# A change to a kernel

A Trainium2 kernel in raw Bass for eight cores. Each change is traced through the code before it is run; then its result is given, and at the end why.

## The inputs

From the reference program:

~~~python
D_MODEL = 1024
BATCH = 8
SEQ = 2048
DEPTH = 1
DEC_BATCH = 32
DEC_SEQ = 32
PAST_LEN = 4096
CHUNK = 64
D_CONV = D_MODEL
D_POOL = D_MODEL
CONV_W = 3
POOL_WINDOWS = (2, 4, 8, 16)
N_POOL_GROUPS = len(POOL_WINDOWS)
POOL_GW = D_POOL // N_POOL_GROUPS
POOL_HIST = max(POOL_WINDOWS) - 1
PLE_DIM = 256
N_IN_COLS = 4 * D_CONV + 2 * D_POOL + 2 * D_MODEL
EPS = 1e-6
kernel_name = "gated_conv_pool_streaming_encoder_step"
def setup_inputs(seed: int = 0) -> dict:
    key = jax.random.key(seed)
    ks = jax.random.split(key, 20)
    f32 = jnp.float32
    nrm = lambda k, shape, scale: jax.random.normal(k, shape, f32) * scale
    return {
        "x_prompt": nrm(ks[0], (BATCH, SEQ, D_MODEL), 1.0),
        "x_sample": nrm(ks[1], (DEC_BATCH, DEC_SEQ, D_MODEL), 1.0),
        "p_prompt": nrm(ks[2], (DEPTH, BATCH, SEQ, PLE_DIM), 1.0),
        "p_sample": nrm(ks[3], (DEPTH, DEC_BATCH, DEC_SEQ, PLE_DIM), 1.0),
        "cache_conv": nrm(ks[4], (DEPTH, DEC_BATCH, CONV_W - 1, D_CONV), 1.0),
        "state_pool": nrm(ks[5], (DEPTH, DEC_BATCH, POOL_HIST, D_POOL), 1.0),
        "g_pre": 1.0 + nrm(ks[6], (DEPTH, D_MODEL), 0.05),
        "w_in": nrm(ks[7], (DEPTH, D_MODEL, N_IN_COLS), D_MODEL ** -0.5),
        "conv_w": nrm(ks[8], (DEPTH, CONV_W, D_CONV), CONV_W ** -0.5),
        "conv_b": nrm(ks[9], (DEPTH, D_CONV), 0.02),
        "w_grp": nrm(ks[10], (DEPTH, N_POOL_GROUPS, POOL_GW, POOL_GW), POOL_GW ** -0.5),
        "pool_scale": 1.0 + nrm(ks[11], (DEPTH, D_POOL), 0.05),
        "w_a_out": nrm(ks[12], (DEPTH, D_CONV, D_MODEL), D_CONV ** -0.5),
        "w_b_out": nrm(ks[13], (DEPTH, D_POOL, D_MODEL), D_POOL ** -0.5),
        "w_o": nrm(ks[14], (DEPTH, D_MODEL, D_MODEL), D_MODEL ** -0.5),
        "g_post": 1.0 + nrm(ks[15], (DEPTH, D_MODEL), 0.05),
        "w_ple": nrm(ks[16], (DEPTH, PLE_DIM, D_MODEL), PLE_DIM ** -0.5),
        "w_pgate": nrm(ks[17], (DEPTH, D_MODEL, D_MODEL), D_MODEL ** -0.5),
    }
~~~

## The kernel

This version passes the check below. Parts that the changes do not touch are left out, as marked.

~~~python
from contextlib import ExitStack
import numpy as np
import concourse.bass as bass
import concourse.mybir as mybir
from concourse.bass_utils import run_bass_kernel_spmd
F32 = mybir.dt.float32
BF16 = mybir.dt.bfloat16
AF = mybir.ActivationFunctionType
ALU = mybir.AluOpType
ENGS = ('pe', 'act', 'dve', 'pool', 'sp')
N_CORES = 8
D = 1024
EPS = 1e-6
WINS = (2, 4, 8, 16)
S_XA, S_BA, S_CA, S_ZA, S_XB, S_ZB, S_GA, S_GB = range(8)
SECS = (S_XA, S_CA, S_BA, S_ZA, S_ZB)
LAT = 0.12
DMA_RATE = ((0.0, 0.36), (4.4, 0.20), (7.0, 0.33), (46.0, 0.30))
DMA_LEAD = 1.3
SW_LEAD = 2.3
DMA_START = 2.6
DMA_TAIL = 0.7
MM = 0.2157
def dma_rate(t):
    return [r for t0, r in DMA_RATE if t0 <= t + 1e-9][-1]
def mm_us(n):
    return n / 2400.0 + 0.0025
def act_us(n, ptrs=0):
    return 0.19 + n / 1200.0 + 0.09 * ptrs
def dve_us(n):
    return 0.16 + n / 960.0
def chain_us(n):
    return 0.31 + n / 960.0
def pool_us(n):
    return 0.25 + n * 0.00205
class Region:
    __slots__ = ('name', 'lastw', 'since')
    def __init__(self, name):
        self.name = name
        self.lastw = []
        self.since = []
class Slot:
    __slots__ = ('ap', 'gate', 'owner', 'past', 'name')
    def __init__(self, ap, name, gate=()):
        self.ap = ap
        self.name = name
        self.gate = list(gate)
        self.owner = None
        self.past = []
class Buf:
    __slots__ = ('pools', 'slot', 'left', 'every', 'reg')
    def __init__(self, pools, name):
        self.pools = pools
        self.slot = None
        self.left = 0
        self.every = []
        self.reg = Region(name)
    @property
    def ap(self):
        return self.slot.ap
class Op:
    __slots__ = ('eng', 'emit', 'dur', 'key', 'deps', 'opens', 'bufs', 'dma', 'sem', 'users', 'missing',
                 'ready', 'done', 'at', 'clk', 'know', 'waits', 'tag', 'seq', 'hold', 'out')
class Plan:
    def __init__(self):
        self.all = []
        self.now = 0.0
        self.seqs = {}
        self.filler = None
        self.filler_until = 0.0
    def op(self, eng, emit, dur, key, ins=(), outs=(), opens=(), dma=None, sem=None, after=(), tag='', seq=None, hold=0.0, out=False):
        o = Op()
        o.eng, o.emit, o.dur, o.key, o.dma, o.sem, o.tag = eng, emit, dur, key, dma, sem, tag
        o.opens = list(opens)
        o.users, o.missing, o.ready, o.done, o.at = [], 0, 0.0, None, None
        o.clk, o.know, o.waits = None, None, None
        o.hold = hold
        o.out = out
        o.seq = None
# ... lines 80 to 123 left out
        def arrive(o):
            ready[o.eng].append(o)
            ready[o.eng].sort(key=lambda z: z.key)
# ... lines 127 to 197 left out
        def ring_next():
            heads = [r for r in rings.values() if r and r[0][0] <= dma_t + 1e-9]
            nxt = [r[0][0] for r in rings.values() if r and r[0][0] > dma_t + 1e-9]
            if heads:
                rate = dma_rate(dma_t) / len(heads)
                return min([dma_t + r[0][1] / rate for r in heads] + nxt + [t0 for t0, _ in DMA_RATE if t0 > dma_t + 1e-9])
            return min(nxt) if nxt else None
# ... lines 205 to 257 left out
        every.sort(key=lambda o: (o.at, pos[id(o)]))
# ... lines 259 to 287 left out
    def out_sems(self):
        last = {}
        for o in self.order['sp']:
            if o.out:
                last[o.sem] = o.at
        return sorted(last, key=last.get)
    def emit_all(self, nc, stack):
        sems = {c: stack.enter_context(nc.semaphore("s_" + c)) for c in self.cnt}
        block = stack.enter_context(nc.Block())
        names = {'pe': 'tensor', 'act': 'scalar', 'dve': 'vector', 'pool': 'gpsimd', 'sp': 'sync'}
        for eng in ENGS:
            def body(e, eng=eng):
                for o in self.order[eng]:
                    for c, v in o.waits:
                        e.wait_ge(sems[c], v)
                    sem = sems[o.clk[0]]
                    inc = 16 if o.dma is not None else 1
                    o.emit(e, lambda ins, sem=sem, inc=inc: ins.then_inc(sem, inc))
                if eng == 'sp':
                    for c in self.out_sems():
                        e.wait_ge(sems[c], self.cnt[c])
# ... lines 309 to 312 left out
def build_program():
    nc = bass.Bass("TRN2", target_bir_lowering=False)
    def din(name, shape):
        return nc.dram_tensor(name, shape, F32, kind="ExternalInput").ap()
    def dout(name, shape):
        return nc.dram_tensor(name, shape, F32, kind="ExternalOutput").ap()
# ... lines 319 to 322 left out
    g_pre = din("g_pre", [1, D])
# ... lines 324 to 334 left out
    wfold = nc.dram_tensor("wfold", [8 * 128, D], BF16, kind="Internal").ap()
    P = Plan()
    OP = P.op
    st = ExitStack()
    with st:
        def sb(name, shape, dt):
            return st.enter_context(nc.sbuf_tensor(name, shape, dt))
        def pool(name, n, shape, dt):
            return [Slot(sb(f"{name}{i}", shape, dt), f"{name}{i}") for i in range(n)]
        ident_b = sb("ident_b", [128, 128], BF16)
# ... lines 345 to 351 left out
        invcnt = sb("invcnt", [128, 4, 16], F32)
# ... lines 353 to 370 left out
        def f32slots(t, n, name, gate=()):
            v = t[:].bitcast(F32)
            return [Slot(v[:, i * 1024:(i + 1) * 1024], f"{name}{i}", gate) for i in range(n)]
        banks = [Slot(st.enter_context(nc.psum_tensor(f"ps{b}", [128, 512], F32)), f"ps{b}") for b in range(8)]
        p_w = [Slot(sb(f"w{i}", [128, 8, 128], BF16), f"w{i}") for i in range(6)]
        mview = mT_[:].rearrange("p (n k c) -> p n k c", n=9, k=8)
        p_wm = [Slot(mview[:, i, :, :], f"wm{i}") for i in range(9)]
        p_wh = []
        p_hq = [Slot(t[:, jj, 0:1024], f"hq{n}{jj}") for n, t in enumerate((vT, qT)) for jj in (6, 7)]
# ... lines 380 to 388 left out
        p_hb = pool("hb", 3, [128, D], BF16)
        p_x1T = pool("x1T", 2, [128, 8, 128], BF16)
        p_pT = pool("pT", 4, [128, 2, 128], BF16)
        R = {}
        def res(name):
            if name not in R:
                R[name] = Region(name)
            return R[name]
        def bank():
            return Buf([banks], "bank")
        idf = Buf([p_s], "idf")
        def f_idf(e, d):
            d(e.memset(idf.ap[:, 0:128], 1.0))
        OP('pool', f_idf, 0.2, -30.9, opens=[idf], tag='idf')
        def f_idf2(e, d):
            d(e.affine_select(out=idf.ap[:, 128:256], in_=idf.ap[:, 0:128], pattern=[[-1, 128]],
                              compare_op=ALU.is_equal, fill=0.0, base=0, channel_multiplier=1))
        OP('pool', f_idf2, 0.3, -30.8, ins=[idf], outs=[idf], tag='idf2')
        OP('dve', lambda e, d: d(e.tensor_copy(out=ident_b[:], in_=idf.ap[:, 128:256])), 0.3, -49.0, ins=[idf], outs=[res("ident")], tag='ident')
        OP('dve', lambda e, d: d(e.memset(ones[0:1, :], 1.0)), 0.1, -47.0, outs=[res("ones")], tag='ones')
        def f_c(e, d):
            e.memset(epsc[:], EPS)
            d(e.memset(mhalf[:], -0.5))
        OP('dve', f_c, 0.2, -49.5, outs=[res("consts")], tag='consts')
        OP('dve', lambda e, d: d(e.memset(stats[:], 0.0)), 0.3, -48.0, outs=[res("stats0")], tag='stats')
        OP('act', lambda e, d: d(e.activation(out=stats[:, 16, 7:8], in_=mhalf[:, 0:1], func=AF.Silu)), 1.6, -40.0,
           ins=[res("consts"), res("stats0")], outs=[res("warm_act")], tag='act0')
        grow = vT_[:].bitcast(F32)[:, 0:1024]
        r_vreg = res("vT_reg")
        wb = bank()
        def warm(n):
            def f(e, d):
                ins = None
                for _ in range(n):
                    ins = e.matmul(wb.ap[:, 0:128], lhsT=ident_b[:], rhs=ident_b[:], start=True, stop=True)
                d(ins)
            return f
        P.filler_dep = OP('pe', warm(4), 0.45, -35.0, ins=[res("ident")], opens=[wb], tag='warm')
        P.filler, P.filler_buf, P.filler_until = warm(4), wb, 12.5
        halves = []
        for half in range(2):
            info = Blk()
            info.half = half
            info.blocks = []
            for b in range(2 if half == 0 else 3):
                k = Blk()
                k.half, k.b = half, b
                k.samp = b == 2
                k.N = 128 if k.samp else 512
                k.rel = b * 512
                k.tok = 2048 if k.samp else half * 1024 + b * 512
                k.tiles = []
                for t in range(k.N // 128):
                    tl = Blk()
                    tl.blk = k
                    tl.rel = k.rel + t * 128
                    tl.row = k.tok + t * 128
                    tl.gi = tl.row // 128
                    k.tiles.append(tl)
                info.blocks.append(k)
            info.tiles = [t for k in info.blocks for t in k.tiles]
            halves.append(info)
        H1, H2 = halves
        def hreg(tl):
            return res(f"h_{tl.gi}")
        def areg(name, j, k):
            return res(f"{name}_{j}_{k.half}_{k.b}")
        T0 = 11.0
        PU = 6 * 8 * MM
        SU = 6 * 8 * mm_us(128)
        T_P1 = [T0, 0.0]
        T_P2 = [T0 + 16 * PU + 4 * 1.8, 0.0]
        T_P1[1] = T_P2[0] + 16 * 4 * 8 * MM
        P3U = 2 * 8 * MM * 2 + 4 * MM
        T_P2[1] = T_P1[1] + 8 * (2 * PU + SU) + 8 * P3U + 8 * 0.4
        T_P3 = T_P2[1] + 8 * 4 * 8 * (2 * MM + mm_us(128))
        norm_ops = []
        early_tr = []
        def norm(tl, key, key_load, pe_tr, load_after=(), hbs=None, hold=0.0, loaded=None, ev='dve'):
            gi = tl.gi
            half = tl.blk.half
            hb = Buf(hbs or [p_hb], f"hb{gi}")
            pk = -60.0 + gi if gi < 8 else key + 0.3
            if loaded is not None:
                x, o = loaded
            else:
                x = Buf([p_x], f"x{gi}")
                o = OP('sp', lambda e, d: d(e.dma_start(out=x.ap, in_=xd[tl.row:tl.row + 128, :])), 0.42, key_load, opens=[x], dma=0.524,
                       after=load_after, tag=f'ldx{gi}', seq='x' if gi < 8 else None)
            tl.load = o
            OP('act', lambda e, d: d(e.activation(out=hb.ap[:], in_=x.ap, func=AF.Square, accum_out=stats[:, gi, 0:1])), 1.25, key + 0.1, hold=hold,
               ins=[x, res("stats0")], outs=[res(f"st0_{gi}")], opens=[hb], tag=f'sq{gi}')
            OP('act', lambda e, d: d(e.activation(out=stats[:, gi, 1:2], in_=stats[:, gi, 0:1], func=AF.Identity, bias=epsc[:, 0:1], scale=1.0 / D)),
               0.39, key + 0.2, ins=[res(f"st0_{gi}"), res("consts")], outs=[res(f"st1_{gi}")], tag=f'ms{gi}')
            tl.pow = OP('pool', lambda e, d: d(e.tensor_tensor(out=stats[:, gi, 2:3], in0=stats[:, gi, 1:2], in1=mhalf[:, 0:1], op=ALU.pow)),
               0.57, pk, ins=[res(f"st1_{gi}"), res("consts")], outs=[res(f"st2_{gi}")], tag=f'pow{gi}')
            cols = ((0, 512), (512, 1024)) if gi == 0 else ((0, 1024),)
            for c0, c1 in cols:
                o = OP('dve', lambda e, d, c0=c0, c1=c1: d(e.scalar_tensor_tensor(
                    out=hb.ap[:, c0:c1], in0=x.ap[:, c0:c1], scalar=stats[:, gi, 2:3],
                    in1=gbc[:, c0:c1], op0=ALU.mult, op1=ALU.mult)),
                    dve_us(c1 - c0), key + 0.4 + 0.0001 * c0, ins=[x, res(f"st2_{gi}")] + [res(f"gbc{h}") for h in range(c0 // 512, c1 // 512)], outs=[hb], tag=f'hb{gi}')
                norm_ops.append(o)
            hv = hT[half]
            if pe_tr:
                tb = bank()
                def f_tr(e, d):
                    ins = None
                    bv = tb.ap[:].bitcast(BF16)
                    for k in range(8):
                        ins = e.transpose(out=bv[:, k * 128:(k + 1) * 128], in_=hb.ap[:, k * 128:(k + 1) * 128], identity=ident_b[:])
                    d(ins)
                o = OP('pe', f_tr, 0.6, key + 0.5, ins=[hb, res("ident")], opens=[tb], tag=f'tr{gi}')
                tl.done_r = hreg(tl)
                if ev == 'act':
                    OP('act', lambda e, d: d(e.copy(out=hv[:, :, tl.rel:tl.rel + 128], in_=tb.ap[:].bitcast(BF16).rearrange("p (k c) -> p k c", k=8))),
                       0.9, key + 0.6, ins=[tb], outs=[hreg(tl)], tag=f'ev{gi}')
                else:
                    OP('dve', lambda e, d: d(e.tensor_copy(out=hv[:, :, tl.rel:tl.rel + 128], in_=tb.ap[:].bitcast(BF16).rearrange("p (k c) -> p k c", k=8))),
                       0.7, key + 0.6, ins=[tb], outs=[hreg(tl)], tag=f'ev{gi}')
                if hbs is not None:
                    early_tr.append(o)
            else:
                o = OP('sp', lambda e, d: d(e.dma_start_transpose(out=hv[:, :, tl.rel:tl.rel + 128], in_=hb.ap[:])), 1.7, key + 0.5,
                       ins=[hb], outs=[hreg(tl)], dma=0.45, sem=f"htr{gi % 4}", tag=f'dtr{gi}')
                if hbs is not None:
                    early_tr.append(o)
        def blkw(t, b):
            return t[b * 128:(b + 1) * 128, :].rearrange("p (k c) -> p k c", k=8)
        def load_w(src, key, pools, name, after=(), rd=(), mb=0.524):
            w = Buf(pools, name)
            w_op = OP('pool', lambda e, d: d(e.dma_start(out=w.ap[:], in_=src)), 0.56, key, ins=list(rd), opens=[w], dma=mb, after=after, tag=name, seq='w')
            return w, w_op
        pe_hist = []
        def group(key, bk, N, parts, w, act, ins, opens, tag):
            def f(e, d):
                ins_ = None
                for kk in range(8):
                    ins_ = e.matmul(bk.ap[:, parts[0]:parts[1]], lhsT=w.ap[:, kk, :], rhs=act(kk), start=(kk == 0), stop=(kk == 7))
                d(ins_)
            o = OP('pe', f, 8 * mm_us(N), key, ins=ins, outs=([] if opens else [bk]), opens=([bk] if opens else []), tag=tag)
            pe_hist.append(o)
            return o
        def kview(ap, k):
            if k.samp:
                return ap[:, 0:128].rearrange("p (s c) -> p s c", s=4)
            return ap[:, 0:k.N]
        def tview(t, j, k):
            if k.samp:
                return t[:, j, k.rel:k.rel + 128].rearrange("p (s c) -> p s c", s=4)
            return t[:, j, k.rel:k.rel + k.N]
        def win(ap, k, off, lo, hi):
            if k.samp:
                return ap[:, 0:4 * (off + 32)].rearrange("p (s c) -> p s c", s=4)[:, :, lo:hi]
            return ap[:, lo:hi]
        def p1_groups(j, k, ws, key, tilewise, gs):
            N = k.N
            hv = hT[k.half]
            bks = [bank() for _ in gs]
            gops = []
            if tilewise:
                for n in tilewise:
                    end = min([c for c in tilewise if c > n] + [len(k.tiles)])
                    for i, g in enumerate(gs):
                        c0, c1 = n * 128, end * 128
                        go = group(key + 1.73 * max(i, n) + 0.1 * n + 0.01 * i, bks[i], c1 - c0, (c0, c1), ws[g],
                                   lambda kk, c0=c0, c1=c1: hv[:, kk, k.rel + c0:k.rel + c1], [ws[g]] + [hreg(t) for t in k.tiles[n:end]], n == 0, f'p1t_{j}_{k.rel // 128}_{g}_{n}')
                        gops.append(go)
            else:
                for i, g in enumerate(gs):
                    gops.append(group(key + 8 * mm_us(N) * i, bks[i], N, (0, N), ws[g], lambda kk: hv[:, kk, k.rel:k.rel + N],
                                      [ws[g]] + [hreg(t) for t in k.tiles], True, f'p1_{k.half}_{j}_{k.b}_{g}'))
            return bks, gops
        def p1_conv(j, k, ws, key, tilewise):
            N = k.N
            Es = 32 if k.samp else N
            (b_xa, b_ca, b_ba, b_za), gops = p1_groups(j, k, ws, key, tilewise, (0, 1, 2, 3))
            cw = lambda t: sml[:, j, t:t + 1]
            sm = res("sml")
            g8 = 8 * mm_us(N)
            ke = key + g8
            U = Buf([p_U], "U")
            tu = res(f"tu{j}")
            if k.samp:
                OP('dve', lambda e, d: d(e.tensor_copy(out=win(U.ap, k, 2, 0, 2), in_=hist[:, j, 0:8].rearrange("p (s c) -> p s c", s=4))),
                   0.16, ke, ins=[res("hist")], opens=[U], after=[gops[0]], tag='uin')
            else:
                OP('dve', lambda e, d: d(e.tensor_copy(out=U.ap[:, 0:2], in_=tails[:, j, 0:2])), 0.16, ke, ins=[tu], opens=[U], after=[gops[0]], tag='uin')
            xa = Buf([p_A], "xa")
            OP('act', lambda e, d: d(e.copy(out=kview(xa.ap, k), in_=kview(b_xa.ap, k))), act_us(N), ke + 0.01, ins=[b_xa], opens=[xa], tag='xa')
            OP('dve', lambda e, d: d(e.tensor_tensor(out=win(U.ap, k, 2, 2, 2 + Es), in0=kview(b_ca.ap, k), in1=kview(xa.ap, k), op=ALU.mult)),
               chain_us(N), ke + g8, ins=[b_ca, xa], outs=[U], tag='u')
            if k.samp:
                OP('dve', lambda e, d: d(e.tensor_copy(out=tails[:, j, 2:10].rearrange("p (s c) -> p s c", s=4), in_=win(U.ap, k, 2, 32, 34))),
                   0.2, ke + 6 * g8, ins=[U, res("tsu")], outs=[res(f"tsu{j}")], tag='uout')
            else:
                OP('dve', lambda e, d: d(e.tensor_copy(out=tails[:, j, 0:2], in_=U.ap[:, N:N + 2])), 0.16, ke + g8 + 0.01, ins=[U], outs=[tu], tag='uout')
            c = Buf([p_B], "c")
            cv = lambda: kview(c.ap, k)
            OP('act', lambda e, d: d(e.activation(out=cv(), in_=win(U.ap, k, 2, 2, 2 + Es), func=AF.Identity, bias=cw(3), scale=cw(2))),
               act_us(N, 2), ke + g8 + 0.02, ins=[U, sm], opens=[c], tag='c0')
            OP('dve', lambda e, d: d(e.scalar_tensor_tensor(out=cv(), in0=win(U.ap, k, 2, 1, 1 + Es), scalar=cw(1), in1=cv(), op0=ALU.mult, op1=ALU.add)),
               chain_us(N), ke + g8 + 0.03, ins=[U, sm, c], outs=[c], tag='c1')
            OP('dve', lambda e, d: d(e.scalar_tensor_tensor(out=cv(), in0=win(U.ap, k, 2, 0, Es), scalar=cw(0), in1=cv(), op0=ALU.mult, op1=ALU.add)),
               chain_us(N), ke + g8 + 0.04, ins=[U, sm, c], outs=[c], tag='c2')
            OP('dve', lambda e, d: d(e.tensor_tensor(out=cv(), in0=kview(b_ba.ap, k), in1=cv(), op=ALU.mult)),
               chain_us(N), ke + 2 * g8 + 0.05, ins=[b_ba, c], outs=[c], tag='c3')
            sz = Buf([p_sz], "sz")
            OP('act', lambda e, d: d(e.activation(out=kview(sz.ap, k), in_=kview(b_za.ap, k), func=AF.Silu)), act_us(N), ke + 3 * g8,
               ins=[b_za], opens=[sz], tag='sza')
            OP('dve', lambda e, d: d(e.tensor_tensor(out=tview(vT, j, k), in0=cv(), in1=kview(sz.ap, k), op=ALU.mult)),
               chain_us(N), ke + 3 * g8 + 0.1, ins=[c, sz, r_vreg], outs=[areg("v", j, k)], after=early_tr if j >= 6 and k.half == 0 else (), tag='v')
        def p1_pool(j, k, ws, key):
            N = k.N
            Es = 32 if k.samp else N
            jp = j // 2
            W = WINS[jp]
# ... lines 606 to 608 left out
            X = Buf([p_X], "X")
# ... lines 610 to 615 left out
            E = 16 + Es
# ... lines 617 to 626 left out
                def f(e, d, cur=cur, nxt=nxt, nlo=nlo, w=w):
                    d(e.tensor_tensor(out=win(nxt.ap, k, 16, nlo, E), in0=win(cur.ap, k, 16, nlo, E), in1=win(cur.ap, k, 16, nlo - w, E - w), op=ALU.add))
# ... lines 629 to 632 left out
            if first:
                fx = Buf([p_sg], "fx")
                OP('dve', lambda e, d: d(e.tensor_tensor(out=fx.ap[:, 0:16], in0=sw.ap[:, 16:32], in1=invcnt[:, jp, :], op=ALU.mult)), 0.2,
                   ke + 1.79, ins=[sw, res("invcnt")], opens=[fx], tag='fx')
            OP('dve', lambda e, d: d(e.scalar_tensor_tensor(out=win(sw.ap, k, 16, 16, E), in0=win(sw.ap, k, 16, 16, E), scalar=1.0 / W,
                                                             in1=win(X.ap, k, 16, 16, E), op0=ALU.mult, op1=ALU.subtract)),
# ... lines 639 to 642 left out
            OP('dve', lambda e, d: d(e.scalar_tensor_tensor(out=tview(qT, j, k), in0=win(sw.ap, k, 16, 16, E), scalar=sml[:, j, 4:5], in1=kview(zb.ap, k),
                                                             op0=ALU.mult, op1=ALU.mult)),
               dve_us(N), ke + 1.9, ins=[sw, zb, res("sml")], outs=[areg("q", j, k)], after=early_tr if j >= 6 and k.half == 0 else (), tag='q2')
        def fold(jp, wt, ws, key):
            for c in range(2):
                w = ws[c]
                for hh in range(2):
                    bk = bank()
                    def f(e, d, bk=bk, c=c, hh=hh):
                        ins = None
                        for i in range(4):
                            kk = 4 * hh + i
                            for cb in range(2):
                                ins = e.matmul(bk.ap[:, i * 128:(i + 1) * 128], lhsT=wt[cb].ap[:, kk, :], rhs=wgrp[:, jp, cb, c * 128:(c + 1) * 128],
                                               start=(cb == 0), stop=(cb == 1))
                        d(ins)
                    OP('pe', f, 8 * mm_us(128), key + 0.45 * (2 * c + hh), ins=list(wt) + [res(f"wgrp{jp}")], opens=[bk], tag=f'fold{jp}')
                    OP('act' if hh else 'dve', (lambda e, d, bk=bk, hh=hh, w=w: d(e.copy(out=w.ap[:, 4 * hh:4 * hh + 4, :], in_=bk.ap[:].rearrange("p (k c) -> p k c", k=4)))) if hh else
                       (lambda e, d, bk=bk, hh=hh, w=w: d(e.tensor_copy(out=w.ap[:, 4 * hh:4 * hh + 4, :], in_=bk.ap[:].rearrange("p (k c) -> p k c", k=4)))),
                       act_us(512) if hh else dve_us(512), key - 30.0 + 0.45 * (2 * c + hh), ins=[bk], outs=[w], tag='foldev')
                j = 2 * jp + c
                OP('sp', lambda e, d, w=w, j=j: d(e.dma_start(out=wfold[j * 128:(j + 1) * 128, :].rearrange("p (k c) -> p k c", k=8), in_=w.ap[:])), 0.42, key + 4.0,
                   ins=[w], outs=[res(f"wfold{j}")], dma=0.26, sem=f"stwf{j % 2}", tag=f'stwf{j}')
        def hist_fold(key):
            bk = bank()
            OP('dve', lambda e, d: d(e.tensor_copy(out=hist16[:], in_=hist[:, :, 8:68])), 0.7, key - 1.0, ins=[res("hist")], outs=[res("hist16")], tag='hist16')
            def f(e, d):
                ins = None
                for j in range(8):
                    jp, c = j // 2, j % 2
                    for cb in range(2):
                        ins = e.matmul(bk.ap[:, j * 60:(j + 1) * 60], lhsT=wgrp[:, jp, cb, c * 128:(c + 1) * 128], rhs=hist16[:, 2 * jp + cb, :],
                                       start=(cb == 0), stop=(cb == 1))
                d(ins)
            OP('pe', f, 1.0, key, ins=[res("hist16")] + [res(f"wgrp{g}") for g in range(4)], opens=[bk], tag='histf')
            OP('dve', lambda e, d: d(e.tensor_copy(out=hist[:, :, 8:68], in_=bk.ap[:, 0:480].rearrange("p (j c) -> p j c", j=8))), 0.7, key + 1.0,
               ins=[bk, res("hist16")], outs=[res("histf")], tag='histev')
        def raw_xb(j, w, key):
            bk = bank()
            def f(e, d):
                ins = None
                for kk in range(8):
                    ins = e.matmul(bk.ap[:, 0:75].rearrange("p (s c) -> p s c", s=5), lhsT=w.ap[:, kk, :],
                                   rhs=hT[1][:, kk, 992:1152].rearrange("p (s c) -> p s c", s=5)[:, :, 17:32], start=(kk == 0), stop=(kk == 7))
                d(ins)
            OP('pe', f, 0.42, key, ins=[w] + [hreg(t) for t in H2.tiles[7:]], opens=[bk], tag=f'raw{j}')
            OP('dve', lambda e, d: d(e.tensor_copy(out=tails[:, j, 10:85], in_=bk.ap[:, 0:75])), 0.25, key + 2.0, ins=[bk, res("tsx")], outs=[res(f"tsx{j}")], tag='rawev')
        p2_last = [None]
        def p2_unit(j, k, ws, key, gate_m):
            N = k.N
            others = [kb for kb in halves[k.half].blocks if kb is not k] if (k.half, j) != (1, 7) else []
            hv = hT[k.half]
            g8 = 8 * mm_us(N) + sum(8 * mm_us(kb.N) for kb in others)
            key = key + sum(8 * mm_us(kb.N) * (1 if others else 4) for kb in halves[k.half].blocks[:k.b])
            bks = [bank() for _ in range(4)]
            srcs = [(lambda kk: hv[:, kk, k.rel:k.rel + N], [hreg(t) for t in k.tiles])] * 2 + [
                (lambda kk: vT[:, kk, k.rel:k.rel + N], [areg("v", jj, k) for jj in range(8)]),
                (lambda kk: qT[:, kk, k.rel:k.rel + N], [areg("q", jj, k) for jj in range(8)])]
            for g, (act, rr) in enumerate(srcs):
                o = group(key + g8 * g, bks[g], N, (0, N), ws[g], act, [ws[g]] + rr, True, f'p2_{k.half}_{j}_{k.b}_{g}')
                (k.p2h if g < 2 else k.p2v).append(o)
            ke = key + 8 * mm_us(N)
            tt = []
            for g in range(2):
                t = Buf([p_A if g == 0 else p_B], "t")
                tt.append(t)
                OP('act', lambda e, d, t=t, g=g: d(e.activation(out=t.ap[:, 0:N], in_=bks[g].ap[:, 0:N], func=AF.Tanh, scale=0.5)), act_us(N), ke + g8 * g,
                   ins=[bks[g]], opens=[t], tag='tanh')
            for g in range(2):
                OP('dve', lambda e, d, g=g: d(e.scalar_tensor_tensor(out=tt[g].ap[:, 0:N], in0=tt[g].ap[:, 0:N], scalar=1.0, in1=bks[2 + g].ap[:, 0:N],
                                                                    op0=ALU.add, op1=ALU.mult)),
                   chain_us(N), ke + g8 * (2 + g), ins=[tt[g], bks[2 + g]], outs=[tt[g]], tag='gate')
            OP('pool', lambda e, d: d(e.tensor_tensor(out=mT[:, j, k.rel:k.rel + N], in0=tt[0].ap[:, 0:N], in1=tt[1].ap[:, 0:N], op=ALU.add)),
               pool_us(N), ke + g8 * 3 + 0.8, ins=tt, outs=[areg("m", j, k)], after=gate_m, tag='m')
        def p3_tile(tl, key, bigx, big, step, pe_tr, last):
            gi = tl.gi
            k = tl.blk
            pT = Buf([p_pT], "pT")
            OP('pool', lambda e, d: d(e.dma_start(out=pT.ap[:], in_=pd[gi * 128:(gi + 1) * 128, :].rearrange("p (k c) -> p k c", k=2))), 0.56, key - 8.0,
               opens=[pT], dma=0.13, tag=f'ldp{gi}')
            x = Buf(bigx, "xr")
            OP('sp', lambda e, d: d(e.dma_start(out=x.ap, in_=xd[tl.row:tl.row + 128, :])), 0.42, key - 8.0, opens=[x], dma=0.524, tag=f'ldxr{gi}')
            ob = [bank(), bank()]
            hb = Buf([p_hb], "x1b")
            ow = Buf(big, "ow")
            for h in range(2):
                def f(e, d, h=h):
                    ins = None
                    for kk in range(8):
                        ins = e.matmul(ob[h].ap[:], lhsT=mT[:, kk, tl.rel:tl.rel + 128], rhs=wo[:, kk, h * 512:(h + 1) * 512], start=(kk == 0), stop=(kk == 7))
                    d(ins)
# ... lines 734 to 755 left out
            if pe_tr:
                tb = bank()
                def f_tr(e, d):
                    ins = None
                    bv = tb.ap[:].bitcast(BF16)
                    for kk in range(8):
                        ins = e.transpose(out=bv[:, kk * 128:(kk + 1) * 128], in_=hb.ap[:, kk * 128:(kk + 1) * 128], identity=ident_b[:])
                    d(ins)
                OP('pe', f_tr, 0.6, key - 4.0, ins=[hb, res("ident")], opens=[tb], tag='x1tr')
                OP('dve', lambda e, d: d(e.tensor_copy(out=x1T.ap[:], in_=tb.ap[:].bitcast(BF16).rearrange("p (k c) -> p k c", k=8))), 0.7, key - 4.0,
                   ins=[tb], opens=[x1T], tag='x1ev')
            else:
                OP('sp', lambda e, d: d(e.dma_start_transpose(out=x1T.ap[:], in_=hb.ap[:])), 1.7, key + 5.0, ins=[hb], opens=[x1T], dma=0.45, tag=f'dtx{gi}')
            pieces = ((0, 256), (256, 512), (512, 768), (768, 896), (896, 1024)) if last else ((0, 512), (512, 1024))
            for h, (c0, c1) in enumerate(pieces):
                sl = slice(c0, c1)
                n = c1 - c0
                bg, be = bank(), bank()
                def f_g(e, d, bg=bg, sl=sl, n=n):
                    ins = None
                    for kk in range(8):
                        ins = e.matmul(bg.ap[:, 0:n], lhsT=x1T.ap[:, kk, :], rhs=wpg[:, kk, sl], start=(kk == 0), stop=(kk == 7))
                    d(ins)
                def f_e(e, d, be=be, sl=sl, n=n):
                    ins = None
                    for kk in range(2):
                        ins = e.matmul(be.ap[:, 0:n], lhsT=pT.ap[:, kk, :], rhs=wple[:, kk, sl], start=(kk == 0), stop=(kk == 1))
                    d(ins)
                og = []
                if not last:
                    og.append(OP('pe', f_g, 8 * mm_us(n), key + step + 0.2 + 0.2 * h, ins=[x1T] + [res(f"wpg{m}") for m in range(8)], opens=[bg], tag=f'g{gi}'))
                OP('pe', f_e, 2 * mm_us(n), key + step + 0.3 + 0.2 * h - (3.0 if last else 0.0), ins=[pT, res("wple")], opens=[be], after=og + (x1_ops if last else []), tag=f'e{gi}')
                if last:
                    OP('pe', f_g, 8 * mm_us(n), key + step + 0.2 + 0.2 * h, ins=[x1T] + [res(f"wpg{m}") for m in range(8)], opens=[bg], tag=f'g{gi}')
                sg = Buf([p_sg, p_A] if last else [p_sg], "sg")
                yr = Region("y") if last else owh[h]
                ke = key + step + 2.0 + (1.1 if last else 2.2) * h
                OP('act', lambda e, d, bg=bg, sg=sg, n=n: d(e.activation(out=sg.ap[:, 0:n], in_=bg.ap[:, 0:n], func=AF.Tanh, scale=0.5)), act_us(n), ke, ins=[bg], opens=[sg], tag='sig')
                OP('dve', lambda e, d, be=be, sg=sg, n=n: d(e.scalar_tensor_tensor(out=sg.ap[:, 0:n], in0=sg.ap[:, 0:n], scalar=1.0, in1=be.ap[:, 0:n], op0=ALU.add, op1=ALU.mult)),
                   dve_us(n), ke + 0.5, ins=[be, sg], outs=[sg], tag='eg')
                eng = 'dve' if last else 'pool'
                OP(eng, lambda e, d, sl=sl, sg=sg, n=n: d(e.tensor_tensor(out=ow.ap[:, sl], in0=sg.ap[:, 0:n], in1=ow.ap[:, sl], op=ALU.add)),
                   (dve_us(n) if eng == 'dve' else pool_us(n)), ke + 0.8, ins=[sg, ow, owh[c0 // 512]], outs=[yr], tag='y')
                if last:
                    OP('sp', lambda e, d, sl=sl: d(e.dma_start(out=yd[tl.row:tl.row + 128, sl], in_=ow.ap[:, sl])), 0.42, ke + 1.0,
                       ins=[ow, yr], dma=0.00052 * n, sem=f"st{h}_{gi}", out=True, tag=f'sty{gi}')
            if not last:
                OP('sp', lambda e, d: d(e.dma_start(out=yd[tl.row:tl.row + 128, :], in_=ow.ap)), 0.42, key + step + 5.0, ins=[ow, owh[0], owh[1]], dma=0.524,
                   sem=f"st_{gi % 4}", out=True, tag=f'sty{gi}')
        x0 = Buf([p_x], "x0")
        x0_load = OP('sp', lambda e, d: d(e.dma_start(out=x0.ap, in_=xd[0:128, :])), 0.42, -39.5, opens=[x0], dma=0.524, tag='ldx0', seq='x')
        OP('sp', lambda e, d: d(e.dma_start(out=grow[0:1, :], in_=g_pre[0:1, :])), 0.4, -39.0, outs=[r_vreg], dma=0.02, sem="ld_g", tag='ldg', seq='x')
        gb = [bank(), bank()]
        for h in range(2):
            OP('pe', lambda e, d, h=h: d(e.matmul(gb[h].ap[:], lhsT=ones[0:1, :], rhs=grow[0:1, h * 512:(h + 1) * 512], start=True, stop=True)),
               1.7, -30.0 + h, ins=[res("ones"), r_vreg], opens=[gb[h]], tag='gbc_mm')
            OP('dve', lambda e, d, h=h: d(e.tensor_copy(out=gbc[:, h * 512:(h + 1) * 512], in_=gb[h].ap[:])), dve_us(512), -29.0 + h,
               ins=[gb[h]], outs=[res(f"gbc{h}")], tag='gbc_cp')
        for n, tl in enumerate(H1.tiles[:5]):
            norm(tl, -20.0 + n, -38.0 + n + (1.0 if n else -1.5), True, loaded=(x0, x0_load) if n == 0 else None, ev='act', hbs=[p_hb, p_hq] if n > 2 else None)
        def f_t0(e, d):
            e.memset(ptail[:], 0.0)
            d(e.memset(tails[:], 0.0))
        OP('pool', f_t0, 0.85, -18.0, after=[H1.tiles[1].pow], outs=[res(f"tu{j}") for j in range(8)] + [res(f"tx{j}") for j in range(8)] + [res("tsu"), res("tsx")], tag='tails0')
        def f_inv(e, d):
            ins = None
            for g, W in enumerate(WINS):
                ins = e.memset(invcnt[:, g, W - 1:16], 1.0 / W)
                for t in range(W - 1):
                    ins = e.memset(invcnt[:, g, t:t + 1], 1.0 / (t + 1))
            d(ins)
        OP('pool', f_inv, 1.1, 8.0, after=[H1.tiles[2].pow], outs=[res("invcnt")], tag='invcnt')
        OP('sp', lambda e, d: d(e.dma_start(out=sml[:], in_=sm5.rearrange("p (j c) -> p j c", j=8))), 0.4, -33.0, outs=[res("sml")], dma=0.3, sem="ld_sml", tag='ldsml', seq='x')
        OP('dve', lambda e, d: d(e.tensor_copy(out=stats[:, 16, 1:2], in_=wb.ap[:, 0:1])), 0.2, -10.5, ins=[wb, H1.tiles[3].done_r], outs=[res("warm_out")], tag='warm_out')
        wins = {}
        w_ops = {}
        def load_secs(half, j, key, pools, secs, after=()):
            ws = wins.setdefault((half, 1, j), [None] * 6)
            for g in secs:
                ws[g], w_ops[(half, j, g)] = load_w(blkw(w_in, SECS[g] * 8 + j), key + 1.5 * g, pools, f'w{half}{j}{g}', after)
        def load_wt(jp, key, pools, after=()):
            wt = []
            wf = [Buf(pools, f'wf{jp}{c}') for c in range(2)]
            for cb in range(2):
                w, o = load_w(w_xbt[(2 * jp + cb) * 128:(2 * jp + cb + 1) * 128, :].rearrange("p (k c) -> p k c", k=8), key + 0.1 * cb, pools, f't{jp}{cb}', after)
                wt.append(w)
            o = OP('pool', lambda e, d: d(e.dma_start(out=wgrp[:, jp, :, :], in_=w_grp[jp * 256:(jp + 1) * 256, :].rearrange("(k p) c -> p k c", k=2))), 0.6,
                   key + 0.3, outs=[res(f"wgrp{jp}")], opens=wf, dma=0.26, sem=f"ld_wgrp{jp}", tag='ldwgrp', seq='w')
            return wt, wf
        def load_p2(half, j, key, pools):
            ws = []
            for g, src in enumerate((blkw(w_in, S_GA * 8 + j), blkw(w_in, S_GB * 8 + j), blkw(w_a_out, j), blkw(w_b_out, j))):
                w, o = load_w(src, key + 1.5 * g, pools, f'v{half}{j}{g}')
                ws.append(w)
            wins[(half, 2, j)] = ws
            return o
        FU = 4 * 8 * mm_us(128)
        G8 = 8 * MM
        def h2_norms(j, kj):
            for n in {2: (), 3: (0, 1), 4: (2, 3), 5: (4, 5), 6: (6, 7), 7: (8,)}[j]:
                norm(H2.tiles[n], kj + 5.0 + 8.0 * (n % 2), kj - 10.0 + 8.0 * (n % 2), False, load_after=[w_ops[(0, j, 4)]], hold=4.0)
        load_secs(0, 0, -32.0, [p_w, p_wm], (0, 1, 2, 3), [H1.tiles[1].load])
        load_secs(0, 1, -22.0, [p_w, p_wm], (0, 1, 2, 3))
        for n, tl in enumerate(H1.tiles[5:]):
            norm(tl, -10.0 + n, -32.0 + n, True, hbs=[p_hq, p_hb], load_after=[w_ops[(0, 1, 1)]], ev='act')
        wt, wf = load_wt(0, -14.0, [p_w, p_wm], [H1.tiles[5].load])
        load_secs(0, 0, -13.0, [p_w, p_wm], (4,))
        load_secs(0, 1, -12.0, [p_w, p_wm], (4,))
        kp = T_P1[0]
        b0 = H1.blocks[0]
        parts = []
        for lo, hi in ((4, 5), (5, 8)):
            k = Blk()
            k.half, k.b, k.samp, k.N, k.rel, k.tiles = 0, 1, False, (hi - lo) * 128, lo * 128, H1.tiles[lo:hi]
            parts.append(k)
        p1_conv(0, b0, wins[(0, 1, 0)], kp, (0, 1, 2, 3))
# ... lines 872 to 878 left out
        for j in range(2):
            wins[(0, 1, j)][5] = wf[j]
            for k in H1.blocks:
                p1_pool(j, k, wins[(0, 1, j)], kp + FU + (2 * j + k.b) * 2 * G8)
        for jp in range(1, 4):
            kp = T_P1[0] + jp * (4 * PU + FU)
            pools = [p_w, p_wm] if jp < 3 else [p_wm, p_w]
            wt, wf = load_wt(jp, (kp - 42.0) if jp > 1 else -8.0, pools)
            for j in (2 * jp, 2 * jp + 1):
                kj = kp + FU + (j % 2) * 2 * PU
                load_secs(0, j, (kj - 40.0) if j > 2 else -6.0, pools, (0, 1, 2, 3, 4))
            fold(jp, wt, wf, kp - 4.0)
            for j in (2 * jp, 2 * jp + 1):
# ... lines 892 to 908 left out
        for name, dst, src, nk in (("wo", wo, w_o, 8), ("wpg", wpg, w_pgate, 8)):
# ... lines 910 to 957 left out
        for n, tl in enumerate(H2.tiles):
# ... lines 959 to 962 left out
_NC_CACHE = {}
def kernel(x_prompt, x_sample, p_prompt, p_sample, cache_conv, state_pool, g_pre, w_in, conv_w, conv_b,
           w_grp, pool_scale, w_a_out, w_b_out, w_o, g_post, w_ple, w_pgate):
    f = lambda a: np.ascontiguousarray(np.asarray(a, dtype=np.float32))
# ... lines 967 to 997 left out
~~~

## The check

Each version is built for the chip and then run in the instruction-level simulator with its race detector on. The run must end, and the outputs must be finite and agree with the reference within bounds. A version can fail by a data race, a semaphore race, a deadlock, NaN or inf, wrong values, a read of memory that it has not written, or a refusal by the build. The simulator fills memory that was never written with NaN and refuses most reads of bytes that still belong to an earlier tile. The race detector takes semaphore waits and drains, with what follows from them, as order. Queue order serves between TensorE's matmuls and transposes, except in the row-tile case below; on another engine it does not order a compute instruction's write after an earlier compute instruction's read, whatever the distance. It also counts as data races, when nothing orders them, two engines on one PSUM bank and 32-partition quadrant, reads included; two matmuls from different row tiles of one tiling mode into one bank and quadrant; and two Pool instructions in which different Q7 cores both read or both write the same 16 partitions, the cores being counted from each operand's start partition. A wait on an engine's compute instruction covers its earlier compute instructions. Most reads of SBUF or PSUM bytes last written under another tensor's name are refused, padding included.

## Change 1, to the kernel above

~~~diff
--- before.py
+++ after.py
@@ -418,10 +418,8 @@
         wb = bank()
         def warm(n):
             def f(e, d):
-                ins = None
-                for _ in range(n):
-                    ins = e.matmul(wb.ap[:, 0:128], lhsT=ident_b[:], rhs=ident_b[:], start=True, stop=True)
-                d(ins)
+                d(e.matmul(wb.ap[:, 0:n * 128].rearrange("p (a c) -> p a c", a=n), lhsT=ident_b[:], rhs=ident_b[:].unsqueeze(1).broadcast_to([128, n, 128]),
+                           start=True, stop=True))
             return f
         P.filler_dep = OP('pe', warm(4), 0.45, -35.0, ins=[res("ident")], opens=[wb], tag='warm')
         P.filler, P.filler_buf, P.filler_until = warm(4), wb, 12.5
@@ -451,6 +449,8 @@
         H1, H2 = halves
         def hreg(tl):
             return res(f"h_{tl.gi}")
+        def hregs(tiles):
+            return [hreg(t) for t in tiles]
         def areg(name, j, k):
             return res(f"{name}_{j}_{k.half}_{k.b}")
         T0 = 11.0
@@ -464,7 +464,7 @@
         T_P3 = T_P2[1] + 8 * 4 * 8 * (2 * MM + mm_us(128))
         norm_ops = []
         early_tr = []
-        def norm(tl, key, key_load, pe_tr, load_after=(), hbs=None, hold=0.0, loaded=None, ev='dve'):
+        def norm(tl, key, key_load, pe_tr, load_after=(), hbs=None, hold=0.0, loaded=None):
             gi = tl.gi
             half = tl.blk.half
             hb = Buf(hbs or [p_hb], f"hb{gi}")
@@ -500,12 +500,8 @@
                     d(ins)
                 o = OP('pe', f_tr, 0.6, key + 0.5, ins=[hb, res("ident")], opens=[tb], tag=f'tr{gi}')
                 tl.done_r = hreg(tl)
-                if ev == 'act':
-                    OP('act', lambda e, d: d(e.copy(out=hv[:, :, tl.rel:tl.rel + 128], in_=tb.ap[:].bitcast(BF16).rearrange("p (k c) -> p k c", k=8))),
-                       0.9, key + 0.6, ins=[tb], outs=[hreg(tl)], tag=f'ev{gi}')
-                else:
-                    OP('dve', lambda e, d: d(e.tensor_copy(out=hv[:, :, tl.rel:tl.rel + 128], in_=tb.ap[:].bitcast(BF16).rearrange("p (k c) -> p k c", k=8))),
-                       0.7, key + 0.6, ins=[tb], outs=[hreg(tl)], tag=f'ev{gi}')
+                OP('act', lambda e, d: d(e.copy(out=hv[:, :, tl.rel:tl.rel + 128], in_=tb.ap[:].bitcast(BF16).rearrange("p (k c) -> p k c", k=8))),
+                   0.9, key + 0.6, ins=[tb], outs=[hreg(tl)], tag=f'ev{gi}')
                 if hbs is not None:
                     early_tr.append(o)
             else:
@@ -552,12 +548,12 @@
                     for i, g in enumerate(gs):
                         c0, c1 = n * 128, end * 128
                         go = group(key + 1.73 * max(i, n) + 0.1 * n + 0.01 * i, bks[i], c1 - c0, (c0, c1), ws[g],
-                                   lambda kk, c0=c0, c1=c1: hv[:, kk, k.rel + c0:k.rel + c1], [ws[g]] + [hreg(t) for t in k.tiles[n:end]], n == 0, f'p1t_{j}_{k.rel // 128}_{g}_{n}')
+                                   lambda kk, c0=c0, c1=c1: hv[:, kk, k.rel + c0:k.rel + c1], [ws[g]] + hregs(k.tiles[n:end]), n == 0, f'p1t_{j}_{k.rel // 128}_{g}_{n}')
                         gops.append(go)
             else:
                 for i, g in enumerate(gs):
                     gops.append(group(key + 8 * mm_us(N) * i, bks[i], N, (0, N), ws[g], lambda kk: hv[:, kk, k.rel:k.rel + N],
-                                      [ws[g]] + [hreg(t) for t in k.tiles], True, f'p1_{k.half}_{j}_{k.b}_{g}'))
+                                      [ws[g]] + hregs(k.tiles), True, f'p1_{k.half}_{j}_{k.b}_{g}'))
             return bks, gops
         def p1_conv(j, k, ws, key, tilewise):
             N = k.N
@@ -662,7 +658,7 @@
                        act_us(512) if hh else dve_us(512), key - 30.0 + 0.45 * (2 * c + hh), ins=[bk], outs=[w], tag='foldev')
                 j = 2 * jp + c
                 OP('sp', lambda e, d, w=w, j=j: d(e.dma_start(out=wfold[j * 128:(j + 1) * 128, :].rearrange("p (k c) -> p k c", k=8), in_=w.ap[:])), 0.42, key + 4.0,
-                   ins=[w], outs=[res(f"wfold{j}")], dma=0.26, sem=f"stwf{j % 2}", tag=f'stwf{j}')
+                   ins=[w], outs=[res(f"wfold{j}")], dma=0.26, sem=f"stwf{j}", tag=f'stwf{j}')
         def hist_fold(key):
             bk = bank()
             OP('dve', lambda e, d: d(e.tensor_copy(out=hist16[:], in_=hist[:, :, 8:68])), 0.7, key - 1.0, ins=[res("hist")], outs=[res("hist16")], tag='hist16')
@@ -685,7 +681,7 @@
                     ins = e.matmul(bk.ap[:, 0:75].rearrange("p (s c) -> p s c", s=5), lhsT=w.ap[:, kk, :],
                                    rhs=hT[1][:, kk, 992:1152].rearrange("p (s c) -> p s c", s=5)[:, :, 17:32], start=(kk == 0), stop=(kk == 7))
                 d(ins)
-            OP('pe', f, 0.42, key, ins=[w] + [hreg(t) for t in H2.tiles[7:]], opens=[bk], tag=f'raw{j}')
+            OP('pe', f, 0.42, key, ins=[w] + hregs(H2.tiles[7:]), opens=[bk], tag=f'raw{j}')
             OP('dve', lambda e, d: d(e.tensor_copy(out=tails[:, j, 10:85], in_=bk.ap[:, 0:75])), 0.25, key + 2.0, ins=[bk, res("tsx")], outs=[res(f"tsx{j}")], tag='rawev')
         p2_last = [None]
         def p2_unit(j, k, ws, key, gate_m):
@@ -695,7 +691,7 @@
             g8 = 8 * mm_us(N) + sum(8 * mm_us(kb.N) for kb in others)
             key = key + sum(8 * mm_us(kb.N) * (1 if others else 4) for kb in halves[k.half].blocks[:k.b])
             bks = [bank() for _ in range(4)]
-            srcs = [(lambda kk: hv[:, kk, k.rel:k.rel + N], [hreg(t) for t in k.tiles])] * 2 + [
+            srcs = [(lambda kk: hv[:, kk, k.rel:k.rel + N], hregs(k.tiles))] * 2 + [
                 (lambda kk: vT[:, kk, k.rel:k.rel + N], [areg("v", jj, k) for jj in range(8)]),
                 (lambda kk: qT[:, kk, k.rel:k.rel + N], [areg("q", jj, k) for jj in range(8)])]
             for g, (act, rr) in enumerate(srcs):
@@ -793,7 +789,7 @@
                 OP('act', lambda e, d, bg=bg, sg=sg, n=n: d(e.activation(out=sg.ap[:, 0:n], in_=bg.ap[:, 0:n], func=AF.Tanh, scale=0.5)), act_us(n), ke, ins=[bg], opens=[sg], tag='sig')
                 OP('dve', lambda e, d, be=be, sg=sg, n=n: d(e.scalar_tensor_tensor(out=sg.ap[:, 0:n], in0=sg.ap[:, 0:n], scalar=1.0, in1=be.ap[:, 0:n], op0=ALU.add, op1=ALU.mult)),
                    dve_us(n), ke + 0.5, ins=[be, sg], outs=[sg], tag='eg')
-                eng = 'dve' if last else 'pool'
+                eng = 'dve' if gi >= 14 else 'pool'
                 OP(eng, lambda e, d, sl=sl, sg=sg, n=n: d(e.tensor_tensor(out=ow.ap[:, sl], in0=sg.ap[:, 0:n], in1=ow.ap[:, sl], op=ALU.add)),
                    (dve_us(n) if eng == 'dve' else pool_us(n)), ke + 0.8, ins=[sg, ow, owh[c0 // 512]], outs=[yr], tag='y')
                 if last:
@@ -803,8 +799,8 @@
                 OP('sp', lambda e, d: d(e.dma_start(out=yd[tl.row:tl.row + 128, :], in_=ow.ap)), 0.42, key + step + 5.0, ins=[ow, owh[0], owh[1]], dma=0.524,
                    sem=f"st_{gi % 4}", out=True, tag=f'sty{gi}')
         x0 = Buf([p_x], "x0")
+        OP('sp', lambda e, d: d(e.dma_start(out=grow[0:1, :], in_=g_pre[0:1, :])), 0.4, -39.8, outs=[r_vreg], dma=0.02, sem="ld_g", tag='ldg', seq='x')
         x0_load = OP('sp', lambda e, d: d(e.dma_start(out=x0.ap, in_=xd[0:128, :])), 0.42, -39.5, opens=[x0], dma=0.524, tag='ldx0', seq='x')
-        OP('sp', lambda e, d: d(e.dma_start(out=grow[0:1, :], in_=g_pre[0:1, :])), 0.4, -39.0, outs=[r_vreg], dma=0.02, sem="ld_g", tag='ldg', seq='x')
         gb = [bank(), bank()]
         for h in range(2):
             OP('pe', lambda e, d, h=h: d(e.matmul(gb[h].ap[:], lhsT=ones[0:1, :], rhs=grow[0:1, h * 512:(h + 1) * 512], start=True, stop=True)),
@@ -812,11 +808,11 @@
             OP('dve', lambda e, d, h=h: d(e.tensor_copy(out=gbc[:, h * 512:(h + 1) * 512], in_=gb[h].ap[:])), dve_us(512), -29.0 + h,
                ins=[gb[h]], outs=[res(f"gbc{h}")], tag='gbc_cp')
         for n, tl in enumerate(H1.tiles[:5]):
-            norm(tl, -20.0 + n, -38.0 + n + (1.0 if n else -1.5), True, loaded=(x0, x0_load) if n == 0 else None, ev='act', hbs=[p_hb, p_hq] if n > 2 else None)
+            norm(tl, -20.0 + n, -38.0 + n + (1.0 if n else -1.5), True, loaded=(x0, x0_load) if n == 0 else None, hbs=[p_hb, p_hq] if n > 2 else None)
         def f_t0(e, d):
             e.memset(ptail[:], 0.0)
             d(e.memset(tails[:], 0.0))
-        OP('pool', f_t0, 0.85, -18.0, after=[H1.tiles[1].pow], outs=[res(f"tu{j}") for j in range(8)] + [res(f"tx{j}") for j in range(8)] + [res("tsu"), res("tsx")], tag='tails0')
+        OP('pool', f_t0, 0.85, -30.0, outs=[res(f"tu{j}") for j in range(8)] + [res(f"tx{j}") for j in range(8)] + [res("tsu"), res("tsx")], tag='tails0')
         def f_inv(e, d):
             ins = None
             for g, W in enumerate(WINS):
@@ -824,7 +820,7 @@
                 for t in range(W - 1):
                     ins = e.memset(invcnt[:, g, t:t + 1], 1.0 / (t + 1))
             d(ins)
-        OP('pool', f_inv, 1.1, 8.0, after=[H1.tiles[2].pow], outs=[res("invcnt")], tag='invcnt')
+        OP('pool', f_inv, 1.1, -29.0, outs=[res("invcnt")], tag='invcnt')
         OP('sp', lambda e, d: d(e.dma_start(out=sml[:], in_=sm5.rearrange("p (j c) -> p j c", j=8))), 0.4, -33.0, outs=[res("sml")], dma=0.3, sem="ld_sml", tag='ldsml', seq='x')
         OP('dve', lambda e, d: d(e.tensor_copy(out=stats[:, 16, 1:2], in_=wb.ap[:, 0:1])), 0.2, -10.5, ins=[wb, H1.tiles[3].done_r], outs=[res("warm_out")], tag='warm_out')
         wins = {}
@@ -854,10 +850,10 @@
         def h2_norms(j, kj):
             for n in {2: (), 3: (0, 1), 4: (2, 3), 5: (4, 5), 6: (6, 7), 7: (8,)}[j]:
                 norm(H2.tiles[n], kj + 5.0 + 8.0 * (n % 2), kj - 10.0 + 8.0 * (n % 2), False, load_after=[w_ops[(0, j, 4)]], hold=4.0)
-        load_secs(0, 0, -32.0, [p_w, p_wm], (0, 1, 2, 3), [H1.tiles[1].load])
+        load_secs(0, 0, -32.0, [p_w, p_wm], (0, 1, 2, 3))
         load_secs(0, 1, -22.0, [p_w, p_wm], (0, 1, 2, 3))
         for n, tl in enumerate(H1.tiles[5:]):
-            norm(tl, -10.0 + n, -32.0 + n, True, hbs=[p_hq, p_hb], load_after=[w_ops[(0, 1, 1)]], ev='act')
+            norm(tl, -10.0 + n, -32.0 + n, True, hbs=[p_hq, p_hb], load_after=[w_ops[(0, 0, 3)]])
         wt, wf = load_wt(0, -14.0, [p_w, p_wm], [H1.tiles[5].load])
         load_secs(0, 0, -13.0, [p_w, p_wm], (4,))
         load_secs(0, 1, -12.0, [p_w, p_wm], (4,))
~~~

### Trace

1. The hunks, in order.
- `warm`: four 128-column matmuls into `wb.ap[:, 0:128]` become one matmul into `wb.ap[:, 0:512]` viewed `[128, 4, 128]`, with `rhs` a step-0 broadcast of `ident_b`.
- `hregs` added and used in `p1_groups`, `raw_xb`, `p2_unit`.
- `norm` loses `ev`; the evacuation of `tb` is always on ScalarE.
- `stwf`: semaphores `stwf0..1` become `stwf0..7`; DRAM `wfold`.
- `p3_tile`: the `y` add runs on VectorE for `gi >= 14`; buffers `sg`, `ow`.
- `ldg` is created before `ldx0`, key -39.8; `grow`, `ld_g`, sequence `x`.
- `tails0` and `invcnt` lose their `after`, keys -30.0 and -29.0; `ptail`, `tails`, `invcnt`.
- `load_secs(0, 0, ..., (0, 1, 2, 3))` loses `after=[H1.tiles[1].load]`.
- The x loads of tiles 5 to 7 follow `w_ops[(0, 0, 3)]` in place of `w_ops[(0, 1, 1)]`.

The body of `Plan.op`, the placement, the wait derivation, the end of `emit_all`, parts of `p1_pool` and `p3_tile`, and `kernel` are left out.

2. Does the warm matmul fit its bank? Both uses are `warm(4)`, so n = 4. The output is columns 0 to 511 of a `[128, 512]` fp32 tensor: 2048 bytes per partition. The Trainium skill's "PSUM — Partial Sum Buffer" allows one matmul at most 512 output columns, one 2 KiB bank, and this is exactly that. The view `p (a c) -> p a c` is contiguous, with steps 128 and 1. `start=True, stop=True` makes it a group of its own, so nothing accumulates onto old contents.

3. Are its operands legal? `rhs` is bf16 in SBUF with pattern partition × 128, step 0 × 4, step 1 × 128: 512 moving elements per partition, matching the 4 × 128 output. Dim 0 still steps one row, and the later dims stay inside the 128 elements of `ident_b`'s row: a = 0, 1, 2, 3 all read elements 0 to 127. A moving operand of three dims is already present in `raw_xb`. Whether a zero step is accepted on the moving operand, the Trainium skill does not say. This point stays open as a possible refusal; no printed line forces one.

4. Who writes and reads around it? `ident_b` is written by the `ident` copy with `outs=[res("ident")]`, and the op keeps `ins=[res("ident")]`. The bank is held by `opens=[wb]`, and `bank()` hands out whole banks, so the extra columns 128 to 511 belong to `wb` alone. The filler repeats the same matmul on TensorE, with full 128-row operands, one row tile; queue order serves there. The single reader is `warm_out`, reading `wb.ap[:, 0:1]` with `ins=[wb, H1.tiles[3].done_r]`. Column 0 still holds column 0 of the identity, finite, and lands in `stats[:, 16, 1:2]`. The increment sits on the matmul through `d(...)`, one per op as before. The filler's ordering against `warm_out` is unchanged as declared.

5. `hregs` returns the same list, element for element. In `p2_unit` the pair is still repeated by `* 2`, and `[ws[g]] + rr` builds a new list each time. The dependencies are identical.

6. Does dropping `ev` move any evacuation? The printed calls with `pe_tr=True` are tiles 0 to 4 and 5 to 7, and both passed `ev='act'`; the diff removes the keyword from both. `h2_norms` passes `False` and takes the DMA transpose branch. The emitted copy is the old ScalarE one, with `ins=[tb]`, `outs=[hreg(tl)]`. The removed VectorE branch was reached by no printed call and takes no wait with it.

7. The store semaphores. j = 2·jp + c runs 0 to 7, so `stwf0` to `stwf7` each carry one DMA and count 0 then 16. Before, `stwf0` served j = 0, 2, 4, 6 up to 64. A wait for 16 on `stwf3` can now be met only by store 3. `emit_all` allocates one semaphore per name in `self.cnt`; six more are needed, against the 256 on the core, of which some are reserved. The total cannot be formed from the printed lines, but the slots shown number in the tens.

8. The `y` engine. Rows run to 2048 + 128, so gi is 0 to 16: H1 holds 0 to 7, H2 holds 8 to 16. Tiles 14, 15, 16 now use VectorE. Which tile is `last` is set in omitted lines; in list order it is 16, inside the set, and either engine is legal for it. For tile 14, h = 0: `sg.ap[:, 0:512]` plus `ow.ap[:, 0:512]`, both SBUF, both from partition 0, so the quadrants match. The neighbour before it on VectorE is `eg`, which writes `sg`; that read-after-write on one engine needs a semaphore. It is declared by `outs=[sg]` and `ins=[sg, ow, owh[c0 // 512]]`, the same form as the VectorE chain `c1`, `c2`, `c3`. The store still lists `ins=[ow, owh[0], owh[1]]` and `y` writes `owh[h]`. For h = 1, columns 512 to 1023 use `owh[1]`. The sum is the same fp32 add.

9. `ldg` first. It writes `grow[0:1, :]` with `outs=[r_vreg]` on its own `ld_g`; the readers `gbc_mm` list `r_vreg`. It needs `grow`, `r_vreg` and `g_pre`, defined far above. `ldg` has no input and is the first to write `r_vreg`, so the swap within sequence `x` forms no cycle.

10. Early memsets on GpSimd: do they meet unordered neighbours? The race rule between Pool instructions concerns the same memory across Q7 cores. `tails0` writes `ptail` and `tails`, `invcnt` writes `invcnt`; the new neighbours `idf`, `idf2` touch `idf.ap`, and the weight loads write their slots by DMA. The removed edges pointed at `pow`, which reads `stats` and `mhalf`, memory these ops never touch. Readers keep their edges: `uin` has `ins=[tu]`, `uout` lists `res("tsu")`, `rawev` lists `res("tsx")`, `fx` lists `res("invcnt")`. The bodies are unchanged: for W = 2, columns 1 to 15 and then column 0; for W = 16, column 15 and then 0 to 14, all disjoint. The declarations of `ptail` and `tails` and the readers of `ptail` are omitted; an earlier zeroing only widens the gap to later readers. `invcnt` is its own `sb` tensor.

11. Ungated weight loads. `p_w` slots are separate tensors, and `p_wm` slots view `mT_`, which `m` writes only in phase 2 behind `gate_m`. The removed edge was to an x load into `p_x`, different memory. Consumers list `ws[g]` in `ins`. The first two calls open 8 of 15 slots, as before.

12. The new `load_after`. `w_ops[(0, 0, 3)]` is filled by `load_secs(0, 0, ..., (0, 1, 2, 3))` two lines above. It precedes `(0, 1, 1)` in sequence `w` and depends on no x load. `load_wt(0, ...)` follows `H1.tiles[5].load`, which follows `w003`, earlier in `w`: a chain without a loop. The slots of `p_x` are still claimed by `opens=[x]` and freed by `sq` and `hb` of earlier tiles, which need no weights.

13. Weighing. No step found a certain fault: the removed edges joined ops on disjoint memory and the data edges remain. Possible faults, by rank: a refusal of the zero-step moving operand, then a race exposed by the new schedule in omitted lines. The riskiest new access is the whole-bank write `wb.ap[:, 0:n * 128]`, closed by `opens=[wb]` and the `[128, 512]` bank shape. The version is expected to pass.

Verdict before the run: it passes the check (chance of passing: 82 in 100).

### Result

The version passed the check. It also gave the right result on a Trainium2 chip.

## Why change 1 passed

A near version failed with a data race:

~~~text
PsumBankConflict: PSUM bank conflict (core 0): DVE READ(ps3) and the earlier Activation READ(ps3) both use PSUM bank 3, partitions 0-31, and nothing orders them: the earlier instruction is Activation instruction #5 and engine DVE is only synchronized with Activation instructions through #3.
Prior Instruction I-5129 : ACT TensorCopy out=[dt.bfloat16@hA_set:[[8192, 128], [1024, 4], [1, 128]]] in=[dt.bfloat16@ps3_set:[[1024, 128], [1, 512]]]  update:S[s_act]++1
Current Instruction I-6180 : DVE TensorCopy out=[dt.bfloat16@hA_set+4096:[[8192, 128], [1024, 4], [1, 128]]] in=[dt.bfloat16@ps3_set+512:[[1024, 128], [1, 512]]]  update:S[s_dve]++1
~~~

From that version to this one:

~~~diff
--- before.py
+++ after.py
@@ -451,5 +451,5 @@
             return res(f"h_{tl.gi}")
         def hregs(tiles):
-            return [hreg(t) for t in tiles] + [res(f'hx{t.gi}') for t in tiles if t.gi < 8]
+            return [hreg(t) for t in tiles]
         def areg(name, j, k):
             return res(f"{name}_{j}_{k.half}_{k.b}")
@@ -501,11 +501,6 @@
                 o = OP('pe', f_tr, 0.6, key + 0.5, ins=[hb, res("ident")], opens=[tb], tag=f'tr{gi}')
                 tl.done_r = hreg(tl)
-                for h, eng in enumerate(('act', 'dve')):
-                    src = lambda h=h: tb.ap[:].bitcast(BF16).rearrange("p (k c) -> p k c", k=8)[:, 4 * h:4 * h + 4, :]
-                    dst = hv[:, 4 * h:4 * h + 4, tl.rel:tl.rel + 128]
-                    if eng == 'act':
-                        OP('act', lambda e, d, src=src, dst=dst: d(e.copy(out=dst, in_=src())), 0.5, key + 0.6, ins=[tb], outs=[hreg(tl) if h == 0 else res(f'hx{gi}')], tag=f'ev{gi}')
-                    else:
-                        OP('dve', lambda e, d, src=src, dst=dst: d(e.tensor_copy(out=dst, in_=src())), 0.42, key + 0.6, ins=[tb], outs=[hreg(tl) if h == 0 else res(f'hx{gi}')], tag=f'ev{gi}')
+                OP('act', lambda e, d: d(e.copy(out=hv[:, :, tl.rel:tl.rel + 128], in_=tb.ap[:].bitcast(BF16).rearrange("p (k c) -> p k c", k=8))),
+                   0.9, key + 0.6, ins=[tb], outs=[hreg(tl)], tag=f'ev{gi}')
                 if hbs is not None:
                     early_tr.append(o)
~~~

The riskiest place is the evacuation of the transpose bank `tb` in `norm`, the hunk that drops `ev`. One op remains, `OP('act', ... e.copy(out=hv[:, :, tl.rel:tl.rel + 128], ...), ins=[tb], outs=[hreg(tl)])`, which reads all 8 × 128 bf16 columns, the whole 2 KiB bank. After the transposes, `tb` has one reader on one engine.

The rule is in the Trainium skill's "PSUM — Partial Sum Buffer": two engines on one bank and 32-partition quadrant collide, reads against reads and disjoint columns included. The check counts this as a data race; message and page agree.

The near version split the copy: h = 0 on ScalarE, h = 1 on VectorE. Both list `ins=[tb]` and write different regions, `hreg(tl)` and `hx{gi}`, so no declared edge joins them. The message matches: I-5129 reads `ps3_set` from offset 0 and I-6180 from `+512`, 512 elements each, the second writing `hA_set+4096`, which is 4 × 1024. VectorE was synchronized with Activation only through #3, and the copy is #5.

The kernel before the change had a VectorE branch, but `if ev == 'act'` / `else` emitted exactly one reader per tile. The widened warm matmul stays inside the bank held by `opens=[wb]`.

The trace in hindsight. Step 6 decided it: the copy left is the single ScalarE reader of `tb`, though the step did not name the two-engine bank rule. One false count: step 12's "two lines above"; `load_secs(0, 0, ...)` stands three lines above the `norm` call using `w_ops[(0, 0, 3)]`. The conclusion holds. Step 10 words the rule between Pool instructions too loosely, as one about the same memory; the check counts the same 16 partitions, with the cores taken from each operand's start partition. The printed memsets and `idf` operands slice no partitions, so each core keeps its own and the step's conclusion stands. Step 3's doubt is settled: the zero-step moving operand built, and the chip result was right. Step 13's doubt about a schedule race is settled for this schedule. Left-out lines carried step 4 (filler order), step 7 (the `fold` call for j = 0 and 1, and the semaphore total), step 8 (`last`), step 10 (`ptail` readers) and step 11 (where the `p_x` slots lie, `mT` aliasing, `gate_m`).

To carry over. When a change alters which engine evacuates a PSUM bank, count the engines that read that bank and quadrant: one reading engine needs no edge between readers, while ScalarE and VectorE, even on disjoint columns, need an order between them, from semaphore waits and drains or what follows from them.
